# A change to a kernel

A Trainium2 kernel in raw Bass. Each change is traced through the code before it is run; then its result is given, and at the end why.

## The inputs

From the reference program:

~~~python
D_MODEL = 1024
BATCH = 1
SEQ = 256
DEPTH = 2
PLE_DIM = 256
NSA_HEADS = 8
NSA_HEAD_DIM = 64
NSA_GROUPS = 2
NSA_Q_PER_GROUP = NSA_HEADS // NSA_GROUPS
CMP_BLOCK = 32
CMP_STRIDE = 16
CMP_HIDDEN = 4 * NSA_HEAD_DIM
SLC_BLOCK = 64
N_SELECT = 16
WINDOW = 512
Q_BLOCK = 128
RET_HEADS = 4
RET_HEAD_DIM = 128
RET_CHUNK = 128
ROPE_BASE = 10000.0
D_FF = 4 * D_MODEL
EPS = 1e-6
MASK_VALUE = -1e30
FORCE_SCORE = 1e4
NSA_Q_W = NSA_HEADS * NSA_HEAD_DIM
NSA_KV_W = NSA_GROUPS * NSA_HEAD_DIM
NSA_GATE_W = 3 * NSA_HEADS
RET_W = RET_HEADS * RET_HEAD_DIM
IN_SPLITS = (NSA_Q_W, NSA_KV_W, NSA_KV_W, NSA_KV_W, NSA_KV_W, NSA_KV_W, NSA_KV_W, NSA_GATE_W,
             RET_W, RET_W, RET_W, RET_W, D_MODEL, D_MODEL)
D_IN = sum(IN_SPLITS)
HEAD_DIM = 64
MIX_WIDTH = D_MODEL
SB_WIDTH = MIX_WIDTH // 2
SB_HEADS = SB_WIDTH // HEAD_DIM
SSM_WIDTH = MIX_WIDTH - SB_WIDTH
SSM_GROUP = 16
SSM_GROUPS = SSM_WIDTH // SSM_GROUP
SSM_STATE = 64
DSA_HEADS = MIX_WIDTH // HEAD_DIM
def setup_inputs(seed=0):
    out = dict(first_inputs(seed))
    for name, value in second_inputs(seed + 1).items():
        if name != "x":
            out[name + "_2"] = value
    return out
def setup_inputs(seed=0):
    import zlib
    import numpy as np
    out = dict(_drawn_inputs(seed))
    spreads = {}
    factors = {'nsa_q_norm': 3.943,
     'nsa_k_norm': 3.636,
     'cmp_pos_k': 6.391,
     'cmp_pos_v': 2.844,
     'norm_ple': 3.099,
     'ssm_log_dt_2': 45.424,
     'ssm_lam_re_2': 64.0,
     'ssm_lam_im_2': 41.56,
     'ssm_b_re_2': 58.056,
     'ssm_b_im_2': 51.784,
     'ssm_c_re_2': 50.904,
     'ssm_c_im_2': 56.312,
     'ssm_b_glu_2': 53.031}
    for name, (base, spread) in spreads.items():
        noise = np.random.default_rng([zlib.crc32(name.encode()), seed]).standard_normal(out[name].shape)
        drawn = base * np.exp(spread * noise) if base else spread * noise
        out[name] = __import__('jax').numpy.asarray(drawn.astype(out[name].dtype))
    for name, factor in factors.items():
        out[name] = (out[name] * factor).astype(out[name].dtype)
    return out
~~~

## The kernel

This version passes the check below. Parts that the changes do not touch are left out, as marked.

~~~python
from contextlib import ExitStack
import numpy as np
import concourse.bass as bass
from concourse import mybir
F32 = mybir.dt.float32
F32R = mybir.dt.float32r
ALU = mybir.AluOpType
ACT = mybir.ActivationFunctionType
AX_X = mybir.AxisListType.X
P = 128
S = 256
TT = S // P
D = 1024
KT = D // P
DEPTH = 2
DFF = 4 * D
FB = DFF // P
BANK = 512
SLOT = 4096
# ... lines 20 to 22 left out
HEADS, DH, GROUPS = 8, 64, 2
NCMP, CMP_STRIDE, CMP_LEN, CMP_HID = 16, 16, 32, 256
Z_Q, Z_KC, Z_VC, Z_KS, Z_VS, Z_KW, Z_VW, Z_GATE = 0, 512, 640, 768, 896, 1024, 1152, 1280
Z_RQ, Z_RK, Z_RV, Z_RG, Z_MA, Z_MB, D_IN = 1304, 1816, 2328, 2840, 3352, 4376, 5400
N_IN = -(-D_IN // BANK)
# ... lines 28 to 83 left out
    put("fold", i[:, None] % 32 == np.arange(32)[None])
    return c
WIDE = [f"c{c}t{t}" for c in range(5) for t in range(TT)]
# ... lines 87 to 93 stand in the diff
AUX += [f"out{n}" for n in range(4)] + [f"np{n}" for n in range(4)]
AUX += [f"ple{n}" for n in range(4)]
assert len(WIDE) % 2 == 0 and len(AUX) % 2 == 0, (len(WIDE), len(AUX))
def _mlp_tiles(pre):
    order = [f"{pre}ff1.0"]
# ... lines 99 to 107 stand in the diff
    return [f"{pre}{kind}{i}" for i in range(n)]
WIDE2 = ["u0", "u1", "sq0", "sq1", "sk0", "sk1", "sv0", "sv1", "y0", "y1", "sA0", "sA1", "y2", "sB0", "sB1", "y3"]
WIDE2 += ["glu0", "glu1"] + _mlp_names("A.", FB // 2, "f")
WIDE2 += ["qi", "kiw", "dk", "dv", "dq0", "dq1", "dq2", "dq3", "do0", "do1", "do2", "do3"] + _mlp_names("B.", FB // 2, "f")
# ... lines 112 to 117 left out
TILES2 += _mlp_tiles("A.")
TILES2 += ["ds3", "ds2", "ds0", "ds1", "dso0", "dso1"]
TILES2 += _mlp_tiles("B.")
SPLITS = [f"in{c}" for c in range(N_IN)] + ["out0", "out1"] + _mlp_tiles("") + ["gate0", "gate1"]
# ... lines 122 to 128 stand in the diff
    places = {name: late[name] if name in late else pairs[turn.index(name) % 2] for name in splits}
    places.update((name, first[name]) for name in splits if name in first)
    return places
PLACES, PLACES2 = _places(SPLITS), _places(SPLITS2)
def split_halves(name):
    return KT * (D_IN - (N_IN - 1) * BANK) // 2 if name == f"in{N_IN - 1}" else SLOT // 2
POOL_SPLITS = [f"in{c}" for c in range(N_IN)] + ["out0", "out1", "sbo0", "sbo1", "dso0", "dso1"]
class Signal:
    def __init__(self, sem, per_layer, start=0):
        self.sem, self.per_layer, self.start = sem, per_layer, start
# ... lines 139 to 147 left out
        self.where, self.count, self.last = where, {}, None
    def up(self, signal, by=1):
        self.count[signal] = self.count.get(signal, 0) + by
        self.last = signal
        return signal.sem
    def at(self, signal, n):
        return self.where.value(signal, n)
    def reached(self):
        return self.at(self.last, self.last.start + self.count[self.last])
# ... lines 157 to 159 left out
class Line:
    def __init__(self, banks, names, ready, saved):
        self.banks, self.names, self.ready, self.saved, self.at = banks, names, ready, saved, 0
    def next(self, name):
        assert self.names[self.at] == name, (self.names[self.at], name)
        self.at += 1
        return self.banks[(self.at - 1) % 2], self.at
    def nth_save(self, name):
        return self.names.index(name) + 3
# ... lines 169 to 173 left out
        self.mm, self.tp, self.next_tile, self.tile_done = mm, tp, next_tile, tile_done
        self.turn_rows, self.rows_by_tile, self.units_by_tile = turn_rows, rows_by_tile, units_by_tile
        self.rows_by_split, self.mlp, self.finish = rows_by_split, mlp, finish
        self.turn_token, self.project = turn_token, project
def bc(ap, axis, n):
    ap = ap.unsqueeze(axis)
    shape = list(ap.shape)
    shape[axis] = n
    return ap.broadcast_to(shape)
# ... lines 183 to 185 left out
def program(nc, ctx, I, out):
# ... lines 187 to 192 left out
    def sig(name, per_layer=0, start=0):
        return Signal(ctx.enter_context(nc.semaphore(name)), per_layer, start)
    ring = [sb(f"ring{i}", [P, SLOT]) for i in range(RING)]
    x = sb("x", [P, TT, D])
    hT = sb("hT", [P, KT, S])
    big = sb("big", [P, TT * D_IN])
    scr = sb("scr", [P, 2304])
    rows = sb("rows", [P, 2048])
    tmp = sb("tmp", [P, 2048])
    const = sb("const", [P, CONST_W])
    work = sb("work", [P, 10848])
    tiny = sb("tiny", [P, 512])
    p_sb = sb("p_sb", [P, TT, PLE])
    pT = sb("pT", [P, 2, S])
# ... lines 207 to 215 left out
    hid_hi = digits("hid_hi", "work", HID, HID)[:, :].rearrange("p (f t) -> p f t", t=S)
    def hid_slot(f):
        return f % (4 * HID_SLOTS)
    ht_hi, ht_lo = (ctx.enter_context(nc.sbuf_tensor(name, [P, KT, S], F32R)) for name in ("ht_hi", "ht_lo"))
    HALF = SLOT // 2
# ... lines 221 to 227 stand in the diff
    def part(lo, width, pattern=None, **sizes):
        ap = work[:, lo:lo + width]
        return ap.rearrange(pattern, **sizes) if pattern else ap
    qT = part(0, 1024, "p (b t) -> p b t", t=S)
    yaT = qT
    kT = part(1024, 512, "p (k t) -> p k t", t=S)
# ... lines 234 to 241 stand in the diff
    kcT = part(10784, 64, "p (g n) -> p g n", g=GROUPS)
    qn = part(6240, 1024, "p (t n) -> p t n", t=TT)
    pc = part(6240, 512, "p (t h n) -> p t h n", t=2, n=32)
# ... lines 245 to 247 left out
    w2 = part(10336, 256, "p (k h d) -> p k h d", k=2, h=2)
    vec_rows = work[0:64, 10592:10720]
    cols = part(10720, 64)
# ... lines 251 to 253 left out
    C_MIX, C_MLP, C_PLE, C_Q, C_K, C_POS = 0, 8, 16, 24, 25, 32
# ... lines 255 to 258 left out
    kss, krr = tiny[:, 172:173], tiny[:, 173:174]
    cmx, csum = tiny[:, 176:192], tiny[:, 192:208]
    yss, yrr = tiny[:, 208:216], tiny[:, 216:224]
# ... lines 262 to 267 stand in the diff
    wide = Line(bank[0:2], WIDE, sig("wide_ready", len(WIDE)), sig("wide_saved", len(WIDE), 2))
    aux = Line(bank[2:4], AUX, sig("aux_ready", len(AUX)), sig("aux_saved", len(AUX), 2))
    act_step, dve_step, pool_step = sig("act_step", 62), sig("dve_step", 51), sig("pool_step", 23)
# ... lines 271 to 274 left out
    zb_ready = sig("zb_ready", 1)
# ... lines 276 to 297 left out
    BATCHES = [(0, 0, 8), (1, 0, 4), (1, 4, 4)]
# ... lines 299 to 307 left out
    def pe_kit(pe, st, wide_, aux_, tiles, splits, places):
        tile = {"at": 0, "owed": 0}
        def mm(o, lhsT, rhs, start, stop, signal=None):
            ins = pe.matmul(o, lhsT, rhs, start=start, stop=stop)
            if signal:
                ins.then_inc(st.up(signal), 1)
            elif tile["owed"]:
                ins.then_inc(st.up(tile_used, tile["owed"]), tile["owed"])
                tile["owed"] = 0
        def tp(o, in_, n=P, signal=None):
            ins = pe.transpose(o, in_, ident[0:n, 0:n])
            if signal:
                ins.then_inc(st.up(signal), 1)
            elif tile["owed"]:
                ins.then_inc(st.up(tile_used, tile["owed"]), tile["owed"])
                tile["owed"] = 0
        def next_tile(name, k, m):
            n = tile["at"]
            assert tiles[n] == name
            pe.wait_ge(tile_in[n % RING].sem, st.at(tile_in[n % RING], 16 * (n // RING + 1)))
            tile["at"] += 1
            return w_tile(n, (k, m))
        def tile_done():
            tile["owed"] += 1
        def turn_rows(names, source, ready=None, counts=(0, 0)):
# ... lines 333 to 348 left out
        def project(fills, names, between, saved=None, counts=(0, 0)):
# ... lines 350 to 370 left out
        def rows_by_tile(line, names, xT, w, k, c0=0, m=BANK):
            for t, name in enumerate(names):
                b, nth = line.next(name)
                pe.wait_ge(line.saved.sem, st.at(line.saved, nth))
                for j in range(k):
                    mm(b[:, 0:m], xT[:, j, t * P:(t + 1) * P], w[:, j, c0:c0 + m], j == 0, j == k - 1,
                       line.ready if j == k - 1 else None)
        def units_by_tile(line, names, w, col=0):
# ... lines 379 to 392 left out
            lo = w_lo[(tile["at"] - 1) % RING][:, 0:k * m].rearrange("p (k n) -> p k n", k=k)
# ... lines 394 to 415 left out
        def mlp(pre, turns, between=None):
            def ff1(n):
# ... lines 418 to 433 left out
                if n == 0:
                    early, late = range(KT // 2), range(KT // 2, KT)
# ... lines 436 to 452 left out
            def ff2(n):
                lo, hi = next_split(f"{pre}ff2.{n}", 4, D)
                wait_split(f"{pre}ff2.{n}", 1)
                pe.wait_ge(hid_lo_ready.sem, st.at(hid_lo_ready, FB // 2 * mlp_nth(pre) + 2 * n + 2))
                for q in range(4):
                    t, c = divmod(q, 2)
                    for k in range(4):
# ... lines 460 to 462 left out
                        tok, col = slice(t * P, (t + 1) * P), slice(c * BANK, (c + 1) * BANK)
# ... lines 464 to 467 left out
                tile_done()
            ff1(0)
            for n in range(1, 8):
                ff1(n)
# ... lines 472 to 479 stand in the diff
        wide_, aux_ = wide.again(WIDE), aux.again(AUX)
        kit = pe_kit(pe, st, wide_, aux_, TILES, SPLITS, PLACES)
        mm, tp, next_tile, tile_done = kit.mm, kit.tp, kit.next_tile, kit.tile_done
        turn_rows, rows_by_tile = kit.turn_rows, kit.rows_by_tile
        def chunk(c, between=None):
            kit.rows_by_split(wide_, [f"c{c}t{t}" for t in range(TT)], f"in{c}", ht_split, (2, 4),
                              min(BANK, D_IN - c * BANK), between)
        def score_batch(b):
            t, h0, nh = BATCHES[b]
            view, keys = batch_view(b)
            if b:
                pe.wait_ge(exp_ready.sem, st.at(exp_ready, b))
            for h in range(h0, h0 + nh):
                g, hg = divmod(h, 4)
                for kind in range(2):
                    last = h == h0 + nh - 1 and kind == 1
                    mm(view[:, (h - h0) * 2 + kind, :], qT[64 * g:64 * g + 64, hg, t * P:(t + 1) * P],
                       kT[64 * g:64 * g + 64, kind, 0:keys], True, True, scores_ready if last else None)
# ... lines 498 to 505 left out
        def weigh_values(b, o, last_signal):
            t, h0, nh = BATCHES[b]
            pe.wait_ge(aux_.saved.sem, st.at(aux_.saved, aux_.nth_save(f"pt{b}.3")))
            for h in range(h0, h0 + nh):
                g = h // 4
                terms = [(pcT[:, 2 * t + h // 4, :], vz[:, h % 4, :])]
                for kind, col in enumerate((Z_VS, Z_VW)):
                    for kt in range(t + 1):
                        blk = ((h - h0) * 2 + kind) * (t + 1) + kt
                        terms.append((ptb[:, blk, :], z[:, kt, col + g * DH:col + (g + 1) * DH]))
                for n, (a, v) in enumerate(terms):
# ... lines 517 to 555 stand in the diff
        for n in range(4):
# ... lines 557 to 562 stand in the diff
            b, nth = aux_.next("w2")
            pe.wait_ge(aux_.saved.sem, st.at(aux_.saved, nth))
            for kind in range(2):
                for half in range(2):
                    mm(b[:, kind * DH:(kind + 1) * DH], hidT[:, kind, half, :], w2[:, kind, half, :],
# ... lines 568 to 571 left out
        pe.wait_ge(aux_.saved.sem, st.at(aux_.saved, aux_.nth_save("w2")))
        b, nth = aux_.next("kcT")
        pe.wait_ge(aux_.saved.sem, st.at(aux_.saved, nth))
        tp(b[:, 0:P], kcd.rearrange("p u d -> p (u d)"), signal=aux_.ready)
        pe.wait_ge(aux_.saved.sem, st.at(aux_.saved, aux_.nth_save("kcT")))
# ... lines 577 to 587 left out
        b, nth = aux_.next("pcT")
# ... lines 589 to 592 left out
        pe.wait_ge(aux_.saved.sem, st.at(aux_.saved, aux_.nth_save("pcT")))
        o, nth = wide_.next("o0")
# ... lines 595 to 599 left out
        o, nth = wide_.next("o1")
# ... lines 601 to 612 left out
        pe.wait_ge(aux_.saved.sem, st.at(aux_.saved, aux_.nth_save("rot3")))
# ... lines 614 to 631 left out
        b, nth = aux_.next("pT")
# ... lines 633 to 637 left out
        pe.wait_ge(wide_.saved.sem, st.at(wide_.saved, wide_.nth_save("o1")))
# ... lines 639 to 652 left out
        pe.wait_ge(aux_.saved.sem, st.at(aux_.saved, aux_.nth_save("ya1")))
        w = next_tile("up_nsa", 4, D)
# ... lines 655 to 657 left out
        pe.wait_ge(aux_.saved.sem, st.at(aux_.saved, aux_.nth_save("yr1")))
        w = next_tile("up_ret", 4, D)
# ... lines 660 to 671 left out
        def turn(t):
            for half in range(2):
                kit.turn_token(t, half, aux_.saved, aux_.nth_save(f"out{2 * t + half}"))
        kit.project([f"out{n}" for n in range(4)], ["out0", "out1"], lambda: turn(0), aux_.saved, mix_turned)
        turn(1)
        kit.mlp("", 4)
# ... lines 678 to 687 stand in the diff
        act.wait_ge(st.last.sem, st.reached())
        act.activation(dst, dst, ACT.Exp, scale=power).then_inc(st.up(signal or act_step), 1)
    eps_tile = sb("eps_tile", [P, 3])
# ... lines 691 to 693 left out
    def act_norm(st, act, signal=None, power=-0.5, squares=gate_t):
# ... lines 695 to 698 left out
    def act_split(st, act, tiles, splits, name, halves=(0, 1)):
        n = tiles.index(name)
        act.wait_ge(tile_in[n % RING].sem, st.at(tile_in[n % RING], 16 * (n // RING + 1)))
        places, width = PLACES if splits is SPLITS else PLACES2, split_halves(name)
        for h in halves:
            place = places[name][h]
            earlier = [tiles.index(o) for o in splits[:splits.index(name)] if place in places[o]]
            before = [TILES.index(o) - len(TILES) for o in SPLITS if place in PLACES[o]]
            n_used = (before + earlier)[-1] + 1 + RING
            if n_used > 0:
                act.wait_ge(tile_used.sem, st.at(tile_used, n_used))
            act.activation(w_hi[place][:, 0:width], ring[n % RING][:, h * width:(h + 1) * width], ACT.Copy) \
                .then_inc(st.up(w_hi_ready), 1)
# ... lines 712 to 717 left out
    def lower_half(st, eng, tiles, splits, name, h):
        n, nth = tiles.index(name), splits.index(name)
        signal, _ = lower_digits(name, splits)
# ... lines 721 to 725 left out
    def hidden_pairs(name):
        kind, _, num = name.rpartition(".")
# ... lines 728 to 742 left out
    def dve_mlp(st, dve, pre, tiles, splits):
        order = _mlp_tiles(pre)
        for here, ahead in zip(order, order[1:]):
            lower_split(st, dve, tiles, splits, ahead)
            for f in hidden_pairs(here):
                at = hid_slot(2 * f)
                hi, lo, h = (v[:, at:at + 2, :] for v in (hid_hi, hid_lo, hid_f))
                dve.wait_ge(hid_hi_ready.sem, st.at(hid_hi_ready, FB // 2 * mlp_nth(pre) + f + 1))
                dve.tensor_tensor(lo, h, hi.bitcast(F32), ALU.subtract).then_inc(st.up(hid_lo_ready), 1)
    def act_layer(act, st):
        wide_, aux_ = wide.again(WIDE), aux.again(AUX)
        def save_chunk(c):
            m = min(BANK, D_IN - c * BANK)
            for t in range(TT):
                b, nth = wide_.next(f"c{c}t{t}")
                act.wait_ge(wide_.ready.sem, st.at(wide_.ready, nth))
                act.activation(z[:, t, c * BANK:c * BANK + m], b[:, 0:m], ACT.Copy, scale=nrr[:, t:t + 1]).then_inc(st.up(wide_.saved), 1)
        def exps(b):
            _, _, nh = BATCHES[b]
# ... lines 762 to 772 left out
        for c in range(3):
            act_split(st, act, TILES, SPLITS, f"in{c + 1}")
            save_chunk(c)
        act_split(st, act, TILES, SPLITS, "in4")
        act.wait_ge(st.last.sem, st.reached())
        act.activation(sq, z[:, :, 0:1152], ACT.Square).then_inc(st.up(sq_ready), 1)
# ... lines 779 to 786 stand in the diff
        act.activation(gates, z[:, :, Z_GATE:Z_GATE + 24], ACT.Sigmoid).then_inc(st.up(gates_ready), 1)
# ... lines 788 to 793 stand in the diff
        act_split(st, act, TILES, SPLITS, "in7", (0,))
        kv, nth = aux_.banks[aux_.names.index("w2") % 2], aux_.names.index("w2") + 1
        act.wait_ge(aux_.ready.sem, st.at(aux_.ready, nth))
        act.activation(kcs, kv[:, 0:DH], ACT.Square, accum_out=kss).then_inc(st.up(act_step), 1)
# ... lines 798 to 800 left out
        for u in range(2):
            act.activation(kcd[:, u, :], kv[:, 0:DH], ACT.Copy, scale=krr).then_inc(st.up(kc_ready if u else act_step), 1)
# ... lines 803 to 811 left out
        b, nth = wide_.next("o0")
# ... lines 813 to 819 left out
        b, nth = wide_.next("o1")
# ... lines 821 to 842 left out
        act.wait_ge(aux_.saved.sem, st.at(aux_.saved, aux_.nth_save("m3")))
# ... lines 844 to 850 left out
        act.wait_ge(aux_.saved.sem, st.at(aux_.saved, aux_.nth_save("out3")))
# ... lines 852 to 864 left out
    def dve_layer(dve, st):
        wide_, aux_ = wide.again(WIDE), aux.again(AUX)
        def tt(o, a, b, op):
            return dve.tensor_tensor(o, a, b, op)
        def tsc(o, a, s1, op0, s2=None, op1=None):
            return dve.tensor_scalar(o, a, s1, s2, op0, op1) if op1 else dve.tensor_scalar(o, a, s1, None, op0)
        def copy(o, a):
            return dve.tensor_copy(o, a)
        def split_turned(names, gain):
            for n, name in enumerate(names):
# ... lines 875 to 881 left out
                copy(hi, h).then_inc(st.up(dve_step), 1)
                dve.wait_ge(st.last.sem, st.reached())
                tt(lo, h, hi.bitcast(F32), ALU.subtract).then_inc(st.up(ht_split), 1)
        def maxima(b):
            t, _, nh = BATCHES[b]
# ... lines 887 to 889 left out
            tt(diag, diag, bc(K["causal"], 1, 2 * nh), ALU.add).then_inc(st.up(dve_step), 1)
            dve.wait_ge(st.last.sem, st.reached())
            dve.tensor_reduce(mx[:, 0:2 * nh], view, AX_X, ALU.max, negate=True).then_inc(st.up(max_ready), 1)
        def probabilities(b):
            t, h0, nh = BATCHES[b]
            _, keys = batch_view(b)
# ... lines 896 to 903 left out
            tt(e, e, bc(wts[:, 0:2 * nh], 2, keys), ALU.mult).then_inc(st.up(probs_ready), 1)
        def save_probs(b):
            for n in range(4):
                bk, nth = aux_.next(f"pt{b}.{n}")
                dve.wait_ge(aux_.ready.sem, st.at(aux_.ready, nth))
                copy(scr[:, n * BANK:(n + 1) * BANK], bk).then_inc(st.up(aux_.saved), 1)
        b, nth = aux_.next("cols")
        dve.wait_ge(aux_.ready.sem, st.at(aux_.ready, nth))
# ... lines 912 to 917 stand in the diff
        dve.wait_ge(rr_ready.sem, st.at(rr_ready, 1))
        rr = rr36.rearrange("p (t n) -> p t n", t=TT)
        for t in range(TT):
            tt(qn[:, t, :].rearrange("p (h g d) -> p g h d", g=GROUPS, d=DH),
               z[:, t, Z_Q:Z_Q + 512].rearrange("p (g h d) -> p g h d", g=GROUPS, d=DH),
               bc(rr[:, t, 0:8].rearrange("p (g h) -> p g h", g=GROUPS), 3, DH), ALU.mult) \
                .then_inc(st.up(dve_step if t else small_used), 1)
# ... lines 925 to 930 stand in the diff
            tsc(qT[:, :, t * P:(t + 1) * P], b.rearrange("p (k t) -> p k t", t=P), cols[:, C_Q:C_Q + 1], ALU.mult,
                DH ** -0.5, ALU.mult).then_inc(st.up(aux_.saved), 1)
# ... lines 933 to 960 stand in the diff
            .then_inc(st.up(gelu_arg), 1)
        dve.wait_ge(gelu_gate.sem, st.at(gelu_gate, 1))
        tt(hidT.rearrange("p k h (r m) -> p (k h) r m", r=4), bc(b[:, 0:P].rearrange("p (n m) -> p n m", m=32), 2, 4),
           bc(he.rearrange("p (n m) -> p n m", m=32), 2, 4), ALU.mult).then_inc(st.up(aux_.saved), 1)
# ... lines 965 to 967 left out
        b, nth = aux_.next("w2")
        dve.wait_ge(kc_ready.sem, st.at(kc_ready, 1))
        tt(vz, bc(b[:, DH:2 * DH], 1, 4), bc(K["own_rows"], 2, DH), ALU.mult).then_inc(st.up(aux_.saved), 1)
        b, nth = aux_.next("kcT")
# ... lines 972 to 987 left out
        tt(pc2, pc2, bc(cmx, 2, 32), ALU.subtract).then_inc(st.up(cmp_arg), 1)
        save_probs(0)
        dve.wait_ge(cmp_exp.sem, st.at(cmp_exp, 1))
        for t in range(TT):
            m = K["cmp_keep"].rearrange("p (t g n) -> p t g n", t=TT, g=GROUPS)[:, t]
            v = pc[:, t].rearrange("p (g h) n -> p g h n", g=GROUPS)
            tt(v, v, bc(m, 2, 4), ALU.mult).then_inc(st.up(dve_step), 1)
# ... lines 995 to 1004 left out
        tt(pc2, pc2, bc(csum, 2, 32), ALU.mult).then_inc(st.up(cmp_ready), 1)
        maxima(1)
        b, nth = aux_.next("pcT")
        dve.wait_ge(aux_.ready.sem, st.at(aux_.ready, nth))
        copy(pcT.rearrange("p b t -> p (b t)"), b).then_inc(st.up(aux_.saved), 1)
        probabilities(1)
        dve.wait_ge(wide_.saved.sem, st.at(wide_.saved, wide_.nth_save("o0")))
# ... lines 1012 to 1015 left out
        for n in range(4):
            bk, nth = aux_.next(aux_names[n])
            dve.wait_ge(aux_.ready.sem, st.at(aux_.ready, nth))
            copy(scr[:, n * BANK:(n + 1) * BANK], bk).then_inc(st.up(aux_.saved), 1)
        for n in range(4):
# ... lines 1021 to 1023 left out
            copy(qkT[:, a, :, t * P:(t + 1) * P], b.rearrange("p (h t) -> p h t", t=P)).then_inc(st.up(aux_.saved), 1)
# ... lines 1025 to 1027 left out
        b, nth = aux_.next("pT")
        dve.wait_ge(aux_.ready.sem, st.at(aux_.ready, nth))
        copy(pT.rearrange("p k t -> p (k t)"), b).then_inc(st.up(aux_.saved), 1)
        for t in range(TT):
            b, nth = aux_.next(f"ya{t}")
            dve.wait_ge(aux_.ready.sem, st.at(aux_.ready, nth))
            copy(yaT[:, :, t * P:(t + 1) * P], b.rearrange("p (h t) -> p h t", t=P)).then_inc(st.up(aux_.saved), 1)
# ... lines 1035 to 1043 left out
        tt(yv, yv, bc(yrr.rearrange("p (t h) -> p t h", t=TT), 3, RD), ALU.mult).then_inc(st.up(dve_step), 1)
# ... lines 1045 to 1047 left out
        for t in range(TT):
            b, nth = aux_.next(f"yr{t}")
            dve.wait_ge(aux_.ready.sem, st.at(aux_.ready, nth))
            copy(yrT[:, :, t * P:(t + 1) * P], b.rearrange("p (h t) -> p h t", t=P)).then_inc(st.up(aux_.saved), 1)
# ... lines 1052 to 1068 left out
        for n in range(4):
# ... lines 1070 to 1074 left out
            copy(hi, b4).then_inc(st.up(dve_step), 1)
# ... lines 1076 to 1080 left out
        def gain(n):
            h, _, _ = turned_by(n)
            half = n % 2
            dve.wait_ge(turned.sem, st.at(turned, n + 1))
            tt(h, scores[:, n * BANK:(n + 1) * BANK].rearrange("p (k t) -> p k t", t=P),
               bc(cols[:, C_MLP + 4 * half:C_MLP + 4 * half + 4], 2, P), ALU.mult).then_inc(st.up(gained), 1)
# ... lines 1087 to 1119 left out
        for n in range(4):
            c, t = divmod(n, 2)
            dve.wait_ge(wide_.saved.sem, st.at(wide_.saved, wide_.nth_save(f"g{n}")))
# ... lines 1123 to 1129 left out
    def pool_layer(pool, st):
# ... lines 1131 to 1133 left out
        pool.wait_ge(chunks.saved.sem, st.at(chunks.saved, chunks.nth_save("c4t1")))
        t4 = [tmp[:, n * 512:(n + 1) * 512].rearrange("p (t h d) -> p t h d", t=TT, d=64) for n in range(4)]
        cos, sin = (bc(K[n].rearrange("p (t d) -> p t d", t=TT), 2, RH) for n in ("cos", "sin"))
        for a, col in enumerate((Z_RQ, Z_RK)):
# ... lines 1138 to 1216 left out
    DSA_BATCHES = [(0, 0, 16), (1, 0, 8), (1, 8, 8)]
# ... lines 1218 to 1220 left out
    def slots(b):
        _, h0, nh = DSA_BATCHES[b]
# ... lines 1223 to 1225 left out
    def sp_tail(sp):
        where = Where()
        sp.wait_ge(ff2_saved.sem, DEPTH * ff2_saved.per_layer)
        def load(dst, src, signal):
            sp.dma_start(dst, src).then_inc(signal.sem, 16)
# ... lines 1231 to 1244 left out
        for n, name in enumerate(TILES2):
            sp.wait_ge(tile_used.sem, where.value(tile_used, n + 1))
            kind, _, num = name.rpartition(".")
# ... lines 1248 to 1262 left out
            if name in ("A.ff1.3", "ds1", "B.ff1.3"):
                done = {"A.ff1.3": 1, "ds1": 2, "B.ff1.3": 3}[name]
                sp.wait_ge(ln_done.sem, 2 * TT * done)
                load_ln(*{1: ("ffn", 0), 2: ("mix", 1), 3: ("ffn", 1)}[done])
        for n in range(2 * TT):
            t, c = divmod(n, 2)
            col = slice(c * BANK, (c + 1) * BANK)
            sp.wait_ge(ln_done.sem, 2 * TT * 3 + n + 1)
            sp.dma_start(out[0][t * P:(t + 1) * P, col], x[:, t, col]).then_inc(stored.sem, 16)
        sp.wait_ge(stored.sem, 2 * TT * 16)
    def pe_tail(pe, st):
        wide_, aux_ = wide.again(WIDE2), aux.again(AUX2)
        kit = pe_kit(pe, st, wide_, aux_, TILES2, SPLITS2, PLACES2)
        mm, tp, next_tile, tile_done = kit.mm, kit.tp, kit.next_tile, kit.tile_done
# ... lines 1277 to 1330 left out
        pe.wait_ge(aux_.saved.sem, st.at(aux_.saved, aux_.nth_save("A.x3")))
# ... lines 1332 to 1335 left out
        b, nth = aux_.next("par")
# ... lines 1337 to 1356 left out
        pe.wait_ge(wide_.saved.sem, st.at(wide_.saved, wide_.nth_save("sk1")))
        pe.wait_ge(aux_.saved.sem, st.at(aux_.saved, aux_.nth_save("bt1")))
# ... lines 1359 to 1383 left out
        pe.wait_ge(wide_.saved.sem, st.at(wide_.saved, wide_.nth_save("sB1")))
# ... lines 1385 to 1389 left out
        pe.wait_ge(aux_.saved.sem, st.at(aux_.saved, aux_.nth_save("ao1")))
# ... lines 1391 to 1403 left out
        b, nth = wide_.next("kiw")
# ... lines 1405 to 1425 left out
        b, nth = wide_.next("dv")
# ... lines 1427 to 1437 left out
        def dsa_scores(b):
            t, _, _ = DSA_BATCHES[b]
# ... lines 1440 to 1458 left out
        def dsa_values(b):
            t, h0, nh = DSA_BATCHES[b]
            pe.wait_ge(aux_.saved.sem, st.at(aux_.saved, aux_.nth_save(f"pt{b}.3")))
            place = {h: n for n, h in enumerate(slots(b))}
# ... lines 1463 to 1485 left out
    def act_tail(act, st):
        wide_, aux_ = wide.again(WIDE2), aux.again(AUX2)
# ... lines 1488 to 1570 left out
        b, nth = wide_.next("kiw")
# ... lines 1572 to 1584 left out
        b, nth = wide_.next("dk")
        act.wait_ge(wide_.ready.sem, st.at(wide_.ready, nth))
        for f in range(2):
            src = b[64 * f:64 * f + 64, :].rearrange("p (u t) -> p u t", t=S)
# ... lines 1589 to 1620 left out
    def dve_tail(dve, st):
        wide_, aux_ = wide.again(WIDE2), aux.again(AUX2)
        def tt(o, a, b, op):
            return dve.tensor_tensor(o, a, b, op)
# ... lines 1625 to 1628 left out
        def copy(o, a):
            return dve.tensor_copy(o, a)
# ... lines 1631 to 1637 left out
        def split_turned(names):
            for n, name in enumerate(names):
# ... lines 1640 to 1644 left out
                copy(hi, b4).then_inc(st.up(dve_step), 1)
# ... lines 1646 to 1657 left out
        def layer_norm(n, add, between=None, turned_first=None):
# ... lines 1659 to 1708 left out
        R = [prow[:, n, :] for n in range(18)]
# ... lines 1710 to 1726 left out
        for _ in range(8):
# ... lines 1728 to 1770 left out
        b, nth = aux_.next("par")
        dve.wait_ge(aux_.ready.sem, st.at(aux_.ready, nth))
        copy(tiny[:, 240:320], b[:, 0:80]).then_inc(st.up(dve_step), 1)
        copy(d_col, b[:, 80:84]).then_inc(st.up(dve_step), 1)
        copy(b_col, b[:, 84:88]).then_inc(st.up(aux_.saved), 1)
# ... lines 1776 to 1779 left out
        for ri, (a, c, op) in enumerate(((cr, ci, ALU.subtract), (ci, cr, ALU.add))):
            dve.wait_ge(st.last.sem, st.reached())
            tt(v1, bin_[:, 0], bc(a, 2, SSM_C), ALU.mult).then_inc(st.up(dve_step), 1)
            tt(v2, bin_[:, 1], bc(c, 2, SSM_C), ALU.mult).then_inc(st.up(dve_step), 1)
# ... lines 1784 to 1790 left out
        copy(cm, cost).then_inc(st.up(dve_step), 1)
        copy(sm, sint).then_inc(st.up(dve_step), 1)
        m = 1
        while m < S:
            a = scr[:, 0:SJ * m].rearrange("p (j t) -> p j t", t=m)
            c = part(8704, SJ * m, "p (j t) -> p j t", t=m)
            for o, p, q, op in ((ctab, cm, sm, ALU.subtract), (stab, sm, cm, ALU.add)):
                dve.wait_ge(st.last.sem, st.reached())
                tt(a, ctab[:, :, 0:m], bc(p, 2, m), ALU.mult).then_inc(st.up(dve_step), 1)
                tt(c, stab[:, :, 0:m], bc(q, 2, m), ALU.mult).then_inc(st.up(dve_step), 1)
# ... lines 1801 to 1809 left out
        for ri in range(2):
            b, nth = aux_.next(f"bt{ri}")
            dve.wait_ge(aux_.ready.sem, st.at(aux_.ready, nth))
            copy(flat(BT[:, ri]), b).then_inc(st.up(aux_.saved), 1)
# ... lines 1814 to 1832 left out
        def scan(j):
# ... lines 1834 to 1841 left out
            tt(v1, b2, bc(ctab[:, j, :], 1, 2), ALU.mult).then_inc(st.up(dve_step), 1)
            tt(v2, b2, bc(stab[:, j, :], 1, 2), ALU.mult).then_inc(st.up(aux_.saved), 1)
# ... lines 1844 to 1851 left out
            if j in TURNED_BY_DVE:
                w, o = (v.rearrange("p (r t) -> p r t", r=2) for v in (wst[j % 2], xst[j % len(xst)]))
                dve.wait_ge(st.last.sem, st.reached())
                tt(v1, w, bc(ctab[:, j, :], 1, 2), ALU.mult).then_inc(st.up(dve_step), 1)
                tt(v2, w, bc(stab[:, j, :], 1, 2), ALU.mult).then_inc(st.up(dve_step), 1)
# ... lines 1857 to 1872 left out
        dve.wait_ge(wide_.saved.sem, st.at(wide_.saved, wide_.nth_save("y3")))
# ... lines 1874 to 1884 left out
        for t in range(TT):
# ... lines 1886 to 1889 left out
            copy(hi, b4).then_inc(st.up(dve_step), 1)
            dve.wait_ge(st.last.sem, st.reached())
            tt(lo, b4, hi.bitcast(F32), ALU.subtract).then_inc(st.up(aux_.saved), 1)
        dve.wait_ge(wide_.saved.sem, st.at(wide_.saved, wide_.nth_save("glu1")))
        tt(y1, y1, ge, ALU.mult).then_inc(st.up(dve_step), 1)
        dve.wait_ge(st.last.sem, st.reached())
        copy(ht_hi[:, 4:8, :], yT).then_inc(st.up(dve_step), 1)
# ... lines 1897 to 1940 left out
        def logits(b):
            t, _, nh = DSA_BATCHES[b]
            view, keys = dsa_view(b)
            dve.wait_ge(dsc_ready.sem, st.at(dsc_ready, b + 1))
            if b:
                dve.wait_ge(aux_.saved.sem, st.at(aux_.saved, aux_.nth_save(f"pt{b - 1}.3")))
# ... lines 1947 to 1953 left out
            tt(e, e, bc(iadd[:, 0:P] if t == 0 else iadd[:, P:384], 1, nh), ALU.add).then_inc(st.up(dve_step), 1)
            dve.wait_ge(st.last.sem, st.reached())
            dve.tensor_reduce(mx[:, 0:nh], e, AX_X, ALU.max, negate=True).then_inc(st.up(dmax_ready), 1)
        def probabilities(b):
            _, _, nh = DSA_BATCHES[b]
            _, keys = dsa_view(b)
# ... lines 1960 to 1963 left out
            tt(e, e, bc(wts[:, 0:nh], 2, keys), ALU.mult).then_inc(st.up(dprobs_ready), 1)
        for b in range(3):
            logits(b)
            probabilities(b)
            if b:
                dve.wait_ge(wide_.saved.sem, st.at(wide_.saved, wide_.nth_save(f"do{b}")))
            for n in range(4):
                bk, nth = aux_.next(f"pt{b}.{n}")
                dve.wait_ge(aux_.ready.sem, st.at(aux_.ready, nth))
                copy(scr[:, n * BANK:(n + 1) * BANK], bk).then_inc(st.up(aux_.saved), 1)
# ... lines 1974 to 1977 left out
    def pool_tail(pool, st):
        wide_, aux_ = wide.again(WIDE2), aux.again(AUX2)
        pool.wait_ge(aux_.saved.sem, st.at(aux_.saved, aux_.nth_save("bt1")))
        for j in range(SJ):
# ... lines 1982 to 1988 left out
            pool.tensor_tensor(v1, w, bc(ctab[:, j, :], 1, 2), ALU.mult).then_inc(st.up(pool_step), 1)
            pool.tensor_tensor(v2, w, bc(stab[:, j, :], 1, 2), ALU.mult).then_inc(st.up(pool_step), 1)
# ... lines 1991 to 1999 left out
    def _(sp):
        sp.dma_start(x[:, :, :], I["x"][0].rearrange("(t p) n -> p t n", p=P)).then_inc(x_in.sem, 16)
        sp.dma_start(const[:, :], I["const"]).then_inc(const_in.sem, 16)
        with sp.Fori(0, DEPTH) as i:
            where = Where(i)
            def src(name):
                return I[name][bass.ds(i, 1)].rearrange("o a b -> (o a) b")
            def vec(name):
                return I[name][bass.ds(i, 1)]
            sp.wait_ge(small_used.sem, i * small_used.per_layer + 1)
# ... lines 2010 to 2014 left out
            for n, v in enumerate(("cmp_pos_k", "cmp_pos_v")):
                small.append((vec_rows[C_POS + 16 * n:C_POS + 16 * n + 16, :],
                              src(v).rearrange("(j l) d -> j (l d)", l=2)))
            for n, v in enumerate(("cmp_w2_k", "cmp_w2_v")):
                small.append((w2[:, n], src(v).rearrange("(h p) d -> p h d", p=P)))
            for dst, s in small[:9]:
# ... lines 2021 to 2046 stand in the diff
                    k, m = KT, BANK
                sp.dma_start(w_tile(n, (k, m)), s.rearrange("(k p) n -> p k n", p=P)) \
                    .then_inc(tile_in[n % RING].sem, 16)
        sp_tail(sp)
    @block.tensor
    def _(pe):
        pe.sem_inc(tile_used.sem, RING)
# ... lines 2054 to 2061 left out
    def _(act):
# ... lines 2063 to 2071 left out
    def _(dve):
# ... lines 2073 to 2086 left out
    def _(pool):
# ... lines 2088 to 2104 left out
    I = {name[3:]: nc.dram_tensor(name, a.shape, mybir.dt.from_np(a.dtype), kind="ExternalInput").ap()
         for name, a in arrays.items()}
# ... lines 2107 to 2109 left out
~~~

## The check

Each version is built for the chip and then run in the instruction-level simulator with its race detector on. The run must end, and the outputs must be finite and agree with the reference within bounds. A version can fail by a data race, a semaphore race, a deadlock, NaN or inf, wrong values, a read of memory that it has not written, or a refusal by the build. The simulator fills memory that was never written with NaN and refuses most reads of bytes that still belong to an earlier tile.

## Change 1, to the kernel above

~~~diff
--- before.py
+++ after.py
@@ -87,7 +87,7 @@
 WIDE += [f"c{c}t{t}" for c in (5, 6, 7) for t in range(TT)] + ["o0"]
 WIDE += [f"c8t{t}" for t in range(TT)] + ["o1"] + [f"c9t{t}" for t in range(TT)] + ["yr0", "yr1"]
 WIDE += [f"c10t{t}" for t in range(TT)] + [f"f{n}" for n in range(FB // 2)] + [f"g{n}" for n in range(4)]
-AUX = ["cols"] + [f"n{n}" for n in range(4)] + ["q0", "q1", "k", "zc", "part0", "part1", "hid", "w2", "kcT", "cmp0", "cmp1"]
+AUX = ["cols"] + [f"n{n}" for n in range(4)] + ["zc", "part0", "part1", "q0", "q1", "k", "hid", "w2", "kcT", "cmp0", "cmp1"]
 AUX += [f"pt0.{n}" for n in range(4)] + ["pcT"] + [f"pt1.{n}" for n in range(4)] + [f"pt2.{n}" for n in range(4)]
 AUX += [f"rot{n}" for n in range(4)] + ["pT", "ya0", "ya1", "yr0", "yr1"]
 AUX += [f"upa{n}" for n in range(4)] + [f"upb{n}" for n in range(4)] + [f"m{n}" for n in range(4)]
@@ -99,9 +99,8 @@
     for n in range(1, 8):
         order += [f"{pre}ff1.{n}", f"{pre}ff2.{n - 1}"]
     return order + [f"{pre}ff2.7"]
-TILES = [f"in{c}" for c in range(5)] + ["w1k", "w1v"] + [f"in{c}" for c in range(5, N_IN)]
-TILES += ["up_nsa", "up_ret", "out0", "out1"] + _mlp_tiles("")
-TILES += ["gate0", "gate1", "ple"]
+TILES = [f"in{c}" for c in range(N_IN)] + ["up_nsa", "up_ret", "out0", "out1"] + _mlp_tiles("")
+TILES += ["gate0", "gate1"]
 assert len(TILES) % RING == 0
 HID_SLOTS = 2
 def _mlp_names(pre, n, kind):
@@ -122,7 +121,8 @@
 SPLITS2 = ["sbo0", "sbo1"] + _mlp_tiles("A.") + ["dso0", "dso1"] + _mlp_tiles("B.")
 def _places(splits):
     pairs = (("work", "big"), ("tmp", "rows"))
-    late = {"in4": ("hT", "work"), "in5": ("hT", "work"), "in6": ("scr", "zb"), "in7": ("work", "zb"),
+    late = {"in0": ("work", "zb"), "in1": ("tmp", "rows"), "in2": ("work", "scr"), "in3": ("tmp", "rows"),
+            "in4": ("hT", "work"), "in5": ("z0", "big"), "in6": ("scr", "zb"), "in7": ("work", "zb"),
             "in8": ("hT", "work"), "in9": ("hT", "work"), "in10": ("hT", "work")}
     first = {"ff1.0": ("scr", "z"), "A.ff1.0": ("scr", "z"), "B.ff1.0": ("scr", "z")}
     turn = [name for name in splits if name not in late]
@@ -221,7 +221,7 @@
     w_hi = {name: digits(f"w_hi_{name}", buffer, lo, HALF)
             for name, buffer, lo in (("work", "work", FB * S), ("big", "big", FB * S), ("tmp", "tmp", 0),
                                      ("rows", "rows", 0), ("hT", "hT", 0), ("zb", "work", 1536), ("scr", "scr", 0),
-                                     ("z", "big", FB * S - HALF))}
+                                     ("z", "big", FB * S - HALF), ("z0", "big", 6 * BANK))}
     w_lo = [digits(f"w_lo{i}", f"ring{i}", 0, SLOT) for i in range(RING)]
     rows_t = rows[:, :].rearrange("p (t n) -> p t n", t=TT)
     gate_t = scr[:, 0:TT * D].rearrange("p (t n) -> p t n", t=TT)
@@ -234,8 +234,17 @@
     zT2 = part(1536, 1088, "p (k g t) -> p k g t", k=2, g=2)
     zb2 = part(2624, 1024, "p (k j g n) -> p k j g n", k=2, j=16, g=2)
     hq, hu, he = (part(lo, 128) for lo in (3648, 3776, 3904))
-    hidp = part(4032, 512, "p (k m) -> p k m", k=2)
+    hidp = part(5184, 512, "p (k m) -> p k m", k=2)
     hidT = part(5184, 512, "p (k h m) -> p k h m", k=2, h=2)
+    W1_Z = 4 * BANK
+    W1_PARTS = [(0, 0, 13, z[:, 0, W1_Z:W1_Z + 13 * CMP_HID]), (0, 13, 3, z[:, 1, W1_Z:W1_Z + 3 * CMP_HID]),
+                (1, 0, 10, z[:, 1, W1_Z + 3 * CMP_HID:W1_Z + 13 * CMP_HID]), (1, 10, 4, part(4032, 4 * CMP_HID)),
+                (1, 14, 2, part(7264, 2 * CMP_HID))]
+    w1 = [[None] * 16 for _ in range(2)]
+    for kind, j0, nj, place in W1_PARTS:
+        for j in range(nj):
+            w1[kind][j0 + j] = place[:, j * CMP_HID:(j + 1) * CMP_HID]
+    w_ple = big[:, 5392:5392 + 2 * D].rearrange("p (k n) -> p k n", k=2)
     kcs = part(5696, 64)
     kcd = part(5824, 128, "p (u d) -> p u d", u=2)
     vz = part(5952, 256, "p (h d) -> p h d", d=DH)
@@ -262,6 +271,7 @@
     const_in, x_in = sig("const_in"), sig("x_in")
     small_in = sig("small_in", 16 * 9)
     late_in = sig("late_in", 16 * 3)
+    w1_in, ple_in = sig("w1_in", 16 * len(W1_PARTS)), sig("ple_in", 16)
     small_used = sig("small_used", 1, 1)
     tile_in = [sig(f"tile_in{r}", 16 * len(TILES) // RING) for r in range(RING)]
     tile_used = sig("tile_used", len(TILES))
@@ -472,8 +482,7 @@
                 ff2(n - 1)
             ff2(7)
         def finish():
-            pe.drain().then_inc(st.up(tile_used, tile["owed"]), tile["owed"])
-            assert tile["at"] == len(tiles)
+            assert tile["at"] == len(tiles) and not tile["owed"]
         return Kit(mm, tp, next_tile, tile_done, turn_rows, rows_by_tile, units_by_tile, rows_by_split, mlp, finish,
                    turn_token, project)
     def pe_layer(pe, st):
@@ -517,39 +526,40 @@
                     last = n == len(terms) - 1
                     mm(o[:, h * DH:(h + 1) * DH], a, v, n == 0, last,
                        last_signal if last and h == h0 + nh - 1 else None)
+        def turn_pair(name, pair):
+            b, nth = aux_.next(name)
+            pe.wait_ge(aux_.saved.sem, st.at(aux_.saved, nth))
+            for n, col in enumerate(pair):
+                for t in range(TT):
+                    tp(b[:, n * S + t * P:n * S + (t + 1) * P], z[:, t, col:col + P],
+                       signal=aux_.ready if n == t == 1 else None)
         pe.wait_ge(small_in.sem, st.at(small_in, 16 * 9))
         b, nth = aux_.next("cols")
         pe.wait_ge(aux_.saved.sem, st.at(aux_.saved, nth))
         mm(b[:, 0:64], vec_rows, ident[0:64, 0:64], True, True, aux_.ready)
         pe.wait_ge(aux_.saved.sem, st.at(aux_.saved, 2))
         turn_rows([f"n{n}" for n in range(4)], x)
-        for c in range(4):
+        for c in range(3):
             chunk(c)
+        pe.wait_ge(wide_.saved.sem, st.at(wide_.saved, wide_.nth_save("c1t1")))
+        turn_pair("zc", (Z_KC, Z_VC))
+        chunk(3)
+        pe.wait_ge(zb_ready.sem, st.at(zb_ready, 1))
+        pe.wait_ge(w1_in.sem, st.at(w1_in, 16 * len(W1_PARTS)))
+        for kind in range(2):
+            b, nth = aux_.next(f"part{kind}")
+            pe.wait_ge(aux_.saved.sem, st.at(aux_.saved, nth))
+            for j in range(16):
+                r = slice(32 * (j % 4), 32 * (j % 4) + 32)
+                mm(b[r, 0:CMP_HID], zb2[:, kind, j].rearrange("p g n -> p (g n)"), w1[kind][j], j < 4, j >= 12,
+                   aux_.ready if j == 15 else None)
         pe.wait_ge(heads_ready.sem, st.at(heads_ready, 1))
         for t in range(TT):
             b, nth = aux_.next(f"q{t}")
             pe.wait_ge(aux_.saved.sem, st.at(aux_.saved, nth))
             for hg in range(4):
                 tp(b[:, hg * P:(hg + 1) * P], qn[:, t, hg * P:(hg + 1) * P], signal=aux_.ready if hg == 3 else None)
-        for name, pair in (("k", (Z_KS, Z_KW)), ("zc", (Z_KC, Z_VC))):
-            b, nth = aux_.next(name)
-            pe.wait_ge(aux_.saved.sem, st.at(aux_.saved, nth))
-            for n, col in enumerate(pair):
-                for t in range(TT):
-                    tp(b[:, n * S + t * P:n * S + (t + 1) * P], z[:, t, col:col + P],
-                       signal=aux_.ready if n == t == 1 else None)
-        chunk(4)
-        pe.wait_ge(zb_ready.sem, st.at(zb_ready, 1))
-        for kind in range(2):
-            w = next_tile("w1" + "kv"[kind], 16, CMP_HID)
-            b, nth = aux_.next(f"part{kind}")
-            pe.wait_ge(aux_.saved.sem, st.at(aux_.saved, nth))
-            for j in range(16):
-                r = slice(32 * (j % 4), 32 * (j % 4) + 32)
-                mm(b[r, 0:CMP_HID], zb2[:, kind, j].rearrange("p g n -> p (g n)"), w[:, j, :], j < 4, j >= 12,
-                   aux_.ready if j == 15 else None)
-            tile_done()
-        score_batch(0)
+        turn_pair("k", (Z_KS, Z_KW))
         pe.wait_ge(aux_.saved.sem, st.at(aux_.saved, aux_.nth_save("part1")))
         b, nth = aux_.next("hid")
         pe.wait_ge(aux_.saved.sem, st.at(aux_.saved, nth))
@@ -557,6 +567,9 @@
             kind, half = divmod(n, 2)
             mm(b[:, n * 32:n * 32 + 32], hidp[:, kind, half * P:(half + 1) * P], K["fold"], True, True,
                aux_.ready if n == 3 else None)
+        chunk(4)
+        pe.wait_ge(aux_.saved.sem, st.at(aux_.saved, aux_.nth_save("k")))
+        score_batch(0)
         def compress():
             pe.wait_ge(aux_.saved.sem, st.at(aux_.saved, aux_.nth_save("hid")))
             pe.wait_ge(late_in.sem, st.at(late_in, 16 * 3))
@@ -678,10 +691,9 @@
         turn_rows([f"np{n}" for n in range(4)], x, ff2_saved, (2, 4))
         for c in range(2):
             kit.rows_by_split(wide_, [f"g{2 * c + t}" for t in range(TT)], f"gate{c}", ht_split, (10, 12))
-        w = next_tile("ple", 2, D)
+        pe.wait_ge(ple_in.sem, st.at(ple_in, 16))
         for c in range(2):
-            rows_by_tile(aux_, [f"ple{2 * c + t}" for t in range(TT)], pT, w, 2, c * BANK)
-        tile_done()
+            rows_by_tile(aux_, [f"ple{2 * c + t}" for t in range(TT)], pT, w_ple, 2, c * BANK)
         kit.finish()
     def act_rsqrt(st, act, dst, src, scale, eps, signal=None, power=-0.5):
         act.activation(dst, src, ACT.Ln, bias=eps_col[eps], scale=scale).then_inc(st.up(act_step), 1)
@@ -779,8 +791,6 @@
         act.wait_ge(ss_ready.sem, st.at(ss_ready, 1))
         act_rsqrt(st, act, rr36, ss36, 1.0 / DH, EPS, rr_ready)
         save_chunk(3)
-        save_chunk(4)
-        act_split(st, act, TILES, SPLITS, "in5")
         hid, nth = aux_.banks[aux_.names.index("hid") % 2], aux_.names.index("hid") + 1
         act.wait_ge(aux_.ready.sem, st.at(aux_.ready, nth))
         act.activation(hq, hid[:, 0:P], ACT.Square, scale=0.044715 ** 0.5).then_inc(st.up(gelu_sq), 1)
@@ -788,6 +798,8 @@
         act.wait_ge(gelu_arg.sem, st.at(gelu_arg, 1))
         act.activation(he, hu, ACT.Sigmoid, scale=2.0 * (2.0 / np.pi) ** 0.5).then_inc(st.up(gelu_gate), 1)
         act.preload_act_table_set("natural_log_exp_and_others")
+        act_split(st, act, TILES, SPLITS, "in5")
+        save_chunk(4)
         act_split(st, act, TILES, SPLITS, "in6")
         exps(0)
         save_chunk(5)
@@ -912,6 +924,24 @@
         copy(cols, b[:, 0:64]).then_inc(st.up(aux_.saved), 1)
         dve.wait_ge(st.last.sem, st.reached())
         split_turned([f"n{n}" for n in range(4)], C_MIX)
+        b, nth = aux_.next("zc")
+        dve.wait_ge(aux_.ready.sem, st.at(aux_.ready, nth))
+        bz = b.rearrange("p (k t) -> p k t", k=2)
+        for g in range(GROUPS):
+            src = bz[64 * g:64 * g + 64]
+            copy(zT2[0:64, :, g, 0:S], src).then_inc(st.up(dve_step), 1)
+            copy(zT2[64:128, :, g, 0:S - 1], src[:, :, 1:S]).then_inc(st.up(dve_step), 1)
+            copy(zT2[0:64, :, g, S:272], src[:, :, S - 1:S].broadcast_to([64, 2, 16])).then_inc(st.up(dve_step), 1)
+            copy(zT2[64:128, :, g, S - 1:272], src[:, :, S - 1:S].broadcast_to([64, 2, 17])) \
+                .then_inc(st.up(aux_.saved if g == 1 else dve_step), 1)
+        dve.wait_ge(st.last.sem, st.reached())
+        for kind in range(2):
+            for g in range(GROUPS):
+                for jh in range(2):
+                    src = zT2[:, kind, g, 16 * jh:16 * jh + S].rearrange("p (n j l) -> p j n l", j=8, l=2)[:, :, :, 0]
+                    pos = cols[:, C_POS + 16 * kind + 8 * jh:C_POS + 16 * kind + 8 * jh + 8]
+                    tt(zb2[:, kind, 8 * jh:8 * jh + 8, g, :], src, bc(pos, 2, NCMP), ALU.add) \
+                        .then_inc(st.up(zb_ready if kind == g == jh == 1 else dve_step), 1)
         dve.wait_ge(sq_ready.sem, st.at(sq_ready, 1))
         dve.tensor_reduce(ss36.rearrange("p (t n) -> p t n", t=TT), sq.rearrange("p t (n d) -> p t n d", d=DH),
                                 AX_X, ALU.add).then_inc(st.up(ss_ready), 1)
@@ -925,6 +955,10 @@
         for n, (col, r0, nh) in enumerate(((Z_KS, 12, 2), (Z_KW, 16, 2))):
             v = z[:, :, col:col + nh * DH].rearrange("p t (h d) -> p t h d", d=DH)
             tt(v, v, bc(rr[:, :, r0:r0 + nh], 3, DH), ALU.mult).then_inc(st.up(heads_ready if n == 1 else dve_step), 1)
+        for kind in range(2):
+            b, nth = aux_.next(f"part{kind}")
+            dve.wait_ge(aux_.ready.sem, st.at(aux_.ready, nth))
+            copy(hidp[:, kind, :], b[:, 0:CMP_HID]).then_inc(st.up(aux_.saved), 1)
         for t in range(TT):
             b, nth = aux_.next(f"q{t}")
             dve.wait_ge(aux_.ready.sem, st.at(aux_.ready, nth))
@@ -933,28 +967,6 @@
         b, nth = aux_.next("k")
         dve.wait_ge(aux_.ready.sem, st.at(aux_.ready, nth))
         tsc(kT.rearrange("p k t -> p (k t)"), b, cols[:, C_K:C_K + 1], ALU.mult).then_inc(st.up(aux_.saved), 1)
-        b, nth = aux_.next("zc")
-        dve.wait_ge(aux_.ready.sem, st.at(aux_.ready, nth))
-        bz = b.rearrange("p (k t) -> p k t", k=2)
-        for g in range(GROUPS):
-            src = bz[64 * g:64 * g + 64]
-            copy(zT2[0:64, :, g, 0:S], src).then_inc(st.up(dve_step), 1)
-            copy(zT2[64:128, :, g, 0:S - 1], src[:, :, 1:S]).then_inc(st.up(dve_step), 1)
-            copy(zT2[0:64, :, g, S:272], src[:, :, S - 1:S].broadcast_to([64, 2, 16])).then_inc(st.up(dve_step), 1)
-            copy(zT2[64:128, :, g, S - 1:272], src[:, :, S - 1:S].broadcast_to([64, 2, 17])) \
-                .then_inc(st.up(aux_.saved if g == 1 else dve_step), 1)
-        dve.wait_ge(st.last.sem, st.reached())
-        for kind in range(2):
-            for g in range(GROUPS):
-                for jh in range(2):
-                    src = zT2[:, kind, g, 16 * jh:16 * jh + S].rearrange("p (n j l) -> p j n l", j=8, l=2)[:, :, :, 0]
-                    pos = cols[:, C_POS + 16 * kind + 8 * jh:C_POS + 16 * kind + 8 * jh + 8]
-                    tt(zb2[:, kind, 8 * jh:8 * jh + 8, g, :], src, bc(pos, 2, NCMP), ALU.add) \
-                        .then_inc(st.up(zb_ready if kind == g == jh == 1 else dve_step), 1)
-        for kind in range(2):
-            b, nth = aux_.next(f"part{kind}")
-            dve.wait_ge(aux_.ready.sem, st.at(aux_.ready, nth))
-            copy(hidp[:, kind, :], b[:, 0:CMP_HID]).then_inc(st.up(aux_.saved), 1)
         b, nth = aux_.next("hid")
         dve.wait_ge(gelu_sq.sem, st.at(gelu_sq, 1))
         dve.scalar_tensor_tensor(out=hu, in0=hq, scalar=1.0, in1=b[:, 0:P], op0=ALU.add, op1=ALU.mult) \
@@ -2021,26 +2033,28 @@
                 sp.dma_start(dst, s).then_inc(small_in.sem, 16)
             for n, name in enumerate(TILES):
                 if n == RING:
+                    for kind, j0, nj, place in W1_PARTS:
+                        s = src("cmp_w1_" + "kv"[kind])[j0 * P:(j0 + nj) * P, :]
+                        sp.dma_start(place.rearrange("p (j n) -> p j n", n=CMP_HID),
+                                     s.rearrange("(j p) n -> p j n", p=P)).then_inc(w1_in.sem, 16)
                     for dst, s in small[9:]:
                         sp.dma_start(dst, s).then_inc(late_in.sem, 16)
                     sp.dma_start(p_sb[:, :, :], I["p"][bass.ds(i, 1)].rearrange("o b s n -> (o b s) n")
                                  .rearrange("(t p) n -> p t n", p=P)).then_inc(late_in.sem, 16)
                 sp.wait_ge(tile_used.sem, where.value(tile_used, n + 1))
+                if name == "ff1.3":
+                    sp.dma_start(w_ple, src("w_ple").rearrange("(k p) n -> p k n", p=P)).then_inc(ple_in.sem, 16)
                 kind, _, num = name.partition(".")
                 if name.startswith("in"):
                     c = int(name[2:])
                     m = min(BANK, D_IN - c * BANK)
                     s, k = src("w_in")[:, c * BANK:c * BANK + m], KT
-                elif name in ("w1k", "w1v"):
-                    s, k, m = src("cmp_w1_" + name[2]), 16, CMP_HID
                 elif name in ("up_nsa", "up_ret"):
                     s, k, m = src("w_" + name), 4, D
                 elif kind == "ff1":
                     s, k, m = src("w_ff1")[:, int(num) * BANK:(int(num) + 1) * BANK], KT, BANK
                 elif kind == "ff2":
                     s, k, m = src("w_ff2")[int(num) * BANK:(int(num) + 1) * BANK, :], 4, D
-                elif name == "ple":
-                    s, k, m = src("w_ple"), 2, D
                 else:
                     c = int(name[-1])
                     s = src("w_out" if name.startswith("out") else "w_ple_gate")[:, c * BANK:(c + 1) * BANK]
~~~

### Trace

1. The hunks, in order.
- `AUX`: `zc, part0, part1` move ahead of `q0, q1, k`; the length is unchanged.
- `TILES`: `w1k`, `w1v` and `ple` go.
- `late`: `in0` to `in3` get fixed places and `in5` becomes `("z0","big")`.
- `w_hi`: new `z0`, big columns 3072 to 5120.
- `hidp` moves to work 5184; `W1_PARTS` and `w_ple` are new views.
- New semaphores `w1_in`, `ple_in`.
- `finish` loses its drain.
- PE: `turn_pair`, parts after chunk 3, chunk 4 and `score_batch(0)` after `hid`.
- PE ple: reads `w_ple`.
- ACT: `in5` split and `save_chunk(4)` move after the gelu.
- DVE: `zc` and the part copies move up.
- SP: five w1 loads at `n == RING`, one ple load at `ff1.3`.

2. Ring arithmetic. Old `TILES` was 5+2+6+4+16+3 = 36; the new one is 11+4+16+2 = 33. RING must divide both, and three ring slots fit every use (`n_used` for `in4` below). 33 % 3 = 0, so the build assert holds, each slot receives 11 tiles per layer, and `tile_in` has 16*33/3 per layer. Slot numbering restarts at 0 each layer consistently.

3. Is `tile_used` complete without the drain? `gate1` leaves `owed` at 1. The first ple matmul has k = 2, j = 0, so it carries no signal and takes the `elif tile["owed"]` branch. `owed` is 0 at the layer's `finish`. PE matmuls complete in program order by the Trainium skill's TensorE page, so the increment covers gate1's reads. Whether `pe_tail` also calls `finish` is in left-out lines; there `ff2(7)` ends with `tile_done()`, and the assert would matter. This stays open.

4. Aux order. PE calls: cols, n0..n3, zc, part0, part1, q0, q1, k, hid. DVE calls: the same, with part copies printed before the q loop. `Line.next` asserts pass. `zc` is index 5, bank 1, nth 6; with start 2 it waits for four saves, cols to n2, and n2 is the earlier tenant of that bank. `part1` (index 7) waits for zc (5), `q0` (8) for part0 (6). ACT finds `hid` by index, which is unchanged.

5. Bytes of the w1 parts. `z` rows are 5400 wide in `big`. Token 0: 2048 to 5376. Token 1: 5400+2048 = 7448 to 8216, then to 5400+5376 = 10776. Work: 4032 to 5056 and 7264 to 7776. Sixteen j per kind: 13+3 and 10+4+2, all filled. The source rows `j0*P:(j0+nj)*P` with `(j p) n -> p j n` match the old `(k p) n` layout.
Against saves: chunks 0 to 3 end at column 2048, exactly the start. `hq, hu, he` end at 4032; `qn` is 6240 to 7264, ending where the last part starts. `hidp` left 4032. No overlap in printed views.

6. Do the w1 loads overwrite live data of layer 0? At layer 1, before `n == RING`, SP has passed `n = 2`: tile_used >= 33+3 = 36, that is RING plus all 33 tiles. gate1's matmuls are done, so `big`, `z` and the hidden digits have been read by PE. The ple matmuls may still run: `w_ple` is big 5392 to 7440, between 5376 and 7448. That closes by 8 columns on one side. Final gate work by other engines is mostly left out; printed `gate_t` is in `scr`.

7. Are w1 bytes read after landing? `pe.wait_ge(w1_in.sem, st.at(w1_in, 16 * len(W1_PARTS)))` waits for all five DMAs, 80, the only full count. Layer 1 raises it only after SP's 36, later than layer 0's wait. Closed, also as a semaphore race. `ple_in` is the same: one load per layer, behind `tile_used`.

8. When are the w1 bytes overwritten? `save_chunk(4)` (columns 2048 to 2560) and the `in5` split into `z0` and `big` (8192 to 10240) both follow ACT's wait for `hid`, and PE issues `hid` after both part groups. Ordered.

9. `in5` as an operand during chunk 5. `save_chunk(5)` for t = 0 writes 2560 to 3072, while `z0` starts at 3072. For t = 1 it writes 7960 to 8472, which meets `big` from 8192. Does that race? It waits for c5t1's ready. `rows_by_split` is partly left out, but names run t0 then t1 and PE finishes in order, so c5t1's last matmul follows the reads if it is last. Chunk 6 overwrites `z0` only later.

10. `in0` in `zb` (work 1536 to 3584). DVE writes `zT2` there after `zc` is ready; PE runs `zc` after chunks 0 to 2, so `in0` is spent. `in2` in `scr`: `sq` is written after `save_chunk(2)`, which waits for c2t1. In layer 1 the `zb` wait is skipped (`n_used` is 7-33+4, negative), but ACT has consumed gate outputs issued after all ff2 matmuls. Parity of the remaining `turn` names is kept, since four names left.

11. `hidp` and `hidT` share 5184 to 5696. `hidT` is written after `gelu_gate`, which follows ACT's wait on hid ready, so the fold matmuls have read `hidp`. Closed.

12. Deadlock walk.
- ACT's `in4` split needs `work` from `in2`: tile_used >= 2+1+3 = 6. `in2` is released by the first `zc` transpose, which needs c1t1 saved; ACT saved it before. 
- PE then runs chunk 3 with c2 saved.
- DVE does zb, waits `sq_ready`, gives `ss_ready`; ACT gives `rr_ready`; DVE gives `heads_ready`, then copies the parts PE already issued before waiting for heads.
- q0 needs part0 saved: available. `hid` follows k; ACT's gelu follows; `in5` needs tile_used 6.
- chunk 4 needs c3 saved, which is before ACT's hid wait. `in7` needs `in4` released, done by the unsignalled matmuls of `score_batch(0)`.
No cycle appears. Pool's internal order is left out; nothing new waits on it before chunk 4.

13. Values. `zc` reads columns 512 to 768, chunk 1, saved by `nth_save("c1t1")` = 3+3. The heads loop scales only Z_KS and Z_KW, so moving `zc` earlier changes nothing. `score_batch(0)` now waits for k saved, which covers qT (q0, q1 come first). Signal counts are unchanged: the DVE block only moved.

14. `w_ple` load. `ff1.3` is tile 20, waiting 21, so tiles to 17 are used. `z` (6144 to 8192) held `ff1.0`, tile 15: free. Token 1's columns 0 to 2040 have their reads done before the up projections. Next layer's chunk saves wait for PE after ple. In the tail, SP's parameter loads start at `ff2_saved`, before the ple matmuls; their destinations are left out, so an overlap with 5392 to 7440 cannot be shown or excluded.

15. Weighing. Every printed place closes. The riskiest new access is the set of w1 DMAs into `big`, closed by SP's earlier `sp.wait_ge(tile_used.sem, where.value(tile_used, n + 1))` and the `w1_in` wait. Open remain the tail's use of `finish` (a build refusal) and tail loads over `w_ple` (a data race), neither supported by a printed line. The forecast is a pass.

Verdict before the run: it passes the check (chance of passing: 70 in 100).

### Result

The version passed the check. It also gave the right result on a Trainium2 chip.

## Why change 1 passed

A near version failed with a data race:

~~~text
RaceCondition: Single-core race (core 0)
WRITE(big) without proper synchronization with prior op READ(big) which is PE instruction #2249, but this WRITE is only synchronized with PE instructions through #2247. The current op is SDMA packets on HWDGE queue of SP (qSPDynamicHW) engines 0,1,2,3,4,5,6,7,8,9,10,11,12,13,14,15 (#65 on engine 0).
Prior Instruction I-3431 :  PE Matmult wait:S[aux_saved]>=R[PE_tmp_3428] out=[dt.float32@psum_set+1536:[[4096, 128], [1, 512]]] in=[dt.float32@big_set+4608:[[10800, 128], [1, 512]], dt.float32@pT_set+128:[[512, 128], [1, 128]]] start_tensor_calc=True stop_tensor_calc=False tile_size=(128, 128) tile_position=(0, 0) 
[cut]
~~~

From that version to this one:

~~~diff
--- before.py
+++ after.py
@@ -245,5 +245,5 @@
         for j in range(nj):
             w1[kind][j0 + j] = place[:, j * CMP_HID:(j + 1) * CMP_HID]
-    w_ple = big[:, 4608:4608 + 2 * D].rearrange("p (k n) -> p k n", k=2)
+    w_ple = big[:, 5392:5392 + 2 * D].rearrange("p (k n) -> p k n", k=2)
     kcs = part(5696, 64)
     kcd = part(5824, 128, "p (u d) -> p u d", u=2)
~~~

The easiest place to break is the next layer's w1 load against the last ple matmuls. SP issues it after `sp.wait_ge(tile_used.sem, where.value(tile_used, n + 1))` at n = 2, that is 33 + 3 = 36. With the drain gone, `gate1`'s owed increment rides on the first ple matmul, so 36 orders SP behind that matmul and not behind the later ones. Only placement protects those: `w_ple = big[:, 5392:5392 + 2 * D]` occupies 5392 to 7440, between the token 0 part (2048 to 5376) and the token 1 parts (7448 to 10776).

The near version put `w_ple` at 4608 to 6656, overlapping the token 0 part in 4608 to 5376. Its message names the read: PE #2249 reads `big_set+4608` for 512 columns, with `pT_set+128` (token block 1) and `start_tensor_calc=True`, the third ple matmul. The write is synchronized only through #2247, two earlier, likely the first ple matmul carrying the increment. The write is an SP DMA, likely the first of `W1_PARTS`; the message does not print its range.

The rule comes from code and message: a semaphore increment orders nothing after the instruction that carries it.

The trace in hindsight. The forecast was right. Step 6 decided it: it saw that the later ple matmuls may still run and placed `w_ple` between 5376 and 7448, the very gap the near version missed.

Step 12's "`in5` needs tile_used 6" does not come from its places: no earlier split uses `z0` or `big`, and `gate0`, tile 31, gives -2 + 1 + 3 = 2; the 6 is SP's wait before it loads tile 5. The walk still closes. Step 5's "No overlap in printed views" is false as written: the `z0` digits (3072 to 5120) and the `big` digits (8192 to 10240) share columns with the w1 parts, and it is step 8's order, not placement, that keeps the `in5` split off them.

Step 14 covers token 1's columns but leaves out token 0's 5392 to 5400, the end of the `Z_MB` range. Steps 9 and 14 rest partly on left-out lines, as does step 10's placing of `sq`. The pass settles the doubts about the tail's `finish` and tail loads over `w_ple`.

To carry over. When a load moves out of a ring into a fixed buffer and a closing drain goes, find which instruction carries the last release increment. Check that no later reader's columns meet what the released DMA writes.
